# A change to a kernel

A Trainium2 kernel in raw Bass. Each change is traced through the code before it is run; then its result is given, and at the end why.

## The inputs

From the reference program:

~~~python
D_MODEL = 2048
BATCH = 1
SEQ = 256
DEPTH = 1
MIX_WIDTH = D_MODEL
DIFF_WIDTH = MIX_WIDTH // 2
MLA_WIDTH = MIX_WIDTH - DIFF_WIDTH
DH_DIFF = 64
DV_DIFF = 2 * DH_DIFF
H_DIFF = DIFF_WIDTH // DV_DIFF
QK_NOPE = 128
QK_ROPE = 64
QK_HEAD = QK_NOPE + QK_ROPE
V_MLA = 128
H_MLA = MLA_WIDTH // V_MLA
Q_LORA = 512
KV_LORA = 256
ROPE_THETA = 10000.0
D_FF = ((8 * D_MODEL + 3 * 256 - 1) // (3 * 256)) * 256
REL_BUCKETS = 32
REL_MAX_DIST = 128
Q_BLOCK = 128
EPS = 1e-6
Q_DIFF_COLS = H_DIFF * 2 * DH_DIFF
K_DIFF_COLS = H_DIFF * 2 * DH_DIFF
V_DIFF_COLS = H_DIFF * DV_DIFF
IN_COLS = Q_DIFF_COLS + K_DIFF_COLS + V_DIFF_COLS + Q_LORA + KV_LORA + QK_ROPE
MIX_WIDTH_2 = D_MODEL
GROUP_WIDTH = MIX_WIDTH_2 // 4
HEAD_DIM = 128
N_HEADS_PER_MIXER = GROUP_WIDTH // HEAD_DIM
CHUNK = 128
SHORT_CONV = 3
CONFORMER_CONV = 31
POOL_WINDOWS = (2, 4, 8, 16)
POOL_GROUP = GROUP_WIDTH // len(POOL_WINDOWS)
D_FF_2 = ((8 * D_MODEL // 3 + 255) // 256) * 256
PLE_DIM = 256
def setup_inputs(seed=0):
    out = dict(first_inputs(seed))
    for name, value in second_inputs(seed + 1).items():
        if name != "x":
            out[name + "_2"] = value
    return out
def setup_inputs(seed=0):
    import zlib
    import numpy as np
    out = dict(_drawn_inputs(seed))
    spreads = {}
    factors = {'g_norm1': 8.0,
     'g_q_diff': 8.0,
     'g_k_diff': 8.0,
     'lambda_vecs': 8.0,
     'g_subln': 24.021,
     'g_q_a': 8.0,
     'g_kv_a': 8.0,
     'g_q_mla': 8.0,
     'g_k_mla': 8.0,
     'g_norm2': 7.48,
     'sgu_ln_g_2': 49.6,
     'sgu_ln_b_2': 200.0,
     'sgu_b_2': 37.192,
     'cf_conv_b_2': 86.373,
     'cf_ln_g_2': 200.0,
     'cf_ln_b_2': 200.0,
     'norm_ple_g_2': 200.0,
     'norm_mix_g_2': 5.242,
     'pool_w_2': 3.689,
     'pool_scale_2': 8.0,
     'norm_ffn_g_2': 8.0,
     'p_2': 8.0,
     'w_ple_gate_2': 8.0,
     'w_ple_proj_2': 8.0}
    for name, (base, spread) in spreads.items():
        noise = np.random.default_rng([zlib.crc32(name.encode()), seed]).standard_normal(out[name].shape)
        drawn = base * np.exp(spread * noise) if base else spread * noise
        out[name] = __import__('jax').numpy.asarray(drawn.astype(out[name].dtype))
    for name, factor in factors.items():
        out[name] = (out[name] * factor).astype(out[name].dtype)
    return out
~~~

## The kernel

This version passes the check below. Parts that the changes do not touch are left out, as marked.

~~~python
import math
from contextlib import ExitStack
import concourse.bass as bass
import numpy as np
from concourse import mybir
F32 = mybir.dt.float32
F32R = mybir.dt.float32r
I32 = mybir.dt.int32
ALU = mybir.AluOpType
ACT = mybir.ActivationFunctionType
AX = mybir.AxisListType
P = 128
# ... lines 13 to 15 left out
KT = D // P
NW = 512
PK = 2
UP = KT // PK
DFF = 5632
FFN_STEPS = DFF // NW
# ... lines 22 to 43 left out
    return next(g for g in range(len(ADA_GROUPS)) if n < ADA_FIRST[g + 1])
# ... lines 45 to 69 left out
def stages():
# ... lines 71 to 73 left out
    first, n = {}, 0
    for name, size in sizes:
        first[name] = n
        n += size
    return first, n
FIRST, PIECES = stages()
LO_DVE = FIRST["ffn1"] + AHEAD
LO_MIX, LO_POOL, LO_PLE = FIRST["in2"] + 6, FIRST["ffn2"] + UP, FIRST["ple_g"] + 6
LOW_RANGES = ((LO_DVE, True), (LO_MIX, False), (LO_POOL, True), (LO_PLE, False),
# ... lines 83 to 115 stand in the diff
IN1_WOVEN = 3
IN1_BANKS = (0, 2, 4, 2, 0, 2, 0, 2)
# ... lines 118 to 131 left out
LATE, LATE_TILES = 1, 4
# ... lines 133 to 136 left out
LEAD = 4
# ... lines 138 to 144 left out
    return next((k for k in range(b - 1, -1, -1) if aux_bank(k) == aux_bank(b)), None)
def build(nc, io):
    with ExitStack() as ctx:
# ... lines 148 to 150 left out
        def at(name, kb, shape, dt=F32):
            return nc.alloc_sbuf_tensor_at(name, shape, dt, offset=base + int(kb * 1024))
# ... lines 153 to 157 left out
        fm_hi = at("fm_hi", 68, [P, KT, S], F32R)
        fm_lo = at("fm_lo", 84, [P, KT, S], F32R)
# ... lines 160 to 219 left out
        hid_hi = at("hid_hi", 154, [P, 4, S], F32R)
        hid_lo = at("hid_lo", 158, [P, 4, S], F32R)
        last_hi = at("last_hi", 130, [P, 4, S], F32R)
        last_lo = at("last_lo", 134, [P, 4, S], F32R)
# ... lines 224 to 227 left out
        part = at("part", 16, [P, 2, 4, S])
# ... lines 229 to 245 left out
        emb_raw = [at(f"emb_raw{u}", 146 + 4 * u if u < 2 else 122 + 4 * u, [P, PK, NW]) for u in range(4)]
        emb_w_lo = [at(f"emb_w_lo{u}", 146 + 4 * u if u < 2 else 122 + 4 * u, [P, PK, NW], F32R) for u in range(4)]
        emb_w_hi = [at(f"emb_w_hi{u}", 154 + 4 * u if u < 2 else 130 + 4 * u, [P, PK, NW], F32R) for u in range(4)]
        emb_first = at("emb_first", 162, [P, TT, D])
# ... lines 250 to 261 stand in the diff
            if f is None:
                return w_hi[:, p % SPLIT, :, :]
            k = (p - f) % FFN_HI
            return w_hi[:, (f + k) % SPLIT, :, :] if k < SPLIT else w_hi_more[k - SPLIT][:, :, :]
        emb_kept = nc.dram_tensor("emb_kept", (P, TT, D), F32, kind="Internal").ap()
# ... lines 267 to 269 left out
        ps = ctx.enter_context(nc.psum_tensor("ps", [P, 8, NW], F32))
        raw_landed = [sem(f"raw_landed{i}") for i in range(RAW)]
        hi_ready, lo_ready, pieces_used = sem("hi_ready"), sem("lo_ready"), sem("pieces_used")
# ... lines 273 to 275 left out
        unit_read, down_read = sem("unit_read"), sem("down_read")
# ... lines 277 to 294 left out
        tanh_done, hidden_ready, hidden_turned = sem("tanh_done"), sem("hidden_ready"), sem("hidden_turned")
        hid_hi_ready, hid_lo_ready = sem("hid_hi_ready"), sem("hid_lo_ready")
# ... lines 297 to 309 left out
        form_summed, form_hi, form_lo, form_used = sem("form_summed"), sem("form_hi"), sem("form_lo"), sem("form_used")
        sum_copied, drain_step, drained = sem("sum_copied"), sem("drain_step"), sem("drained")
        gate_read, up_read = sem("gate_read"), sem("up_read")
        mixed_raw, mixed_hi_ready, mixed_lo_ready = sem("mixed_raw"), sem("mixed_hi_ready"), sem("mixed_lo_ready")
# ... lines 314 to 349 left out
        def sp_ffn(sp, piece, name, g_view, u_view, d_view, between=None):
# ... lines 351 to 355 left out
            with sp.Fori(0, FFN_STEPS - 1) as i:
                for m in range(24):
                    p = i * 24 + f + 16 + m
                    slot = (f + 16 + m) % RAW
                    if m < 16:
                        part, j = step_source(m)
# ... lines 362 to 450 left out
        def act_block2(env, operand_hi, squares_x, operand_while):
            act, split, splits, split_body = env
# ... lines 453 to 550 left out
            for u in range(4):
# ... lines 552 to 560 left out
                for t in range(TT):
                    if u == 3 and t == 0:
                        act.wait_ge(first_tile, 2)
                    elif u == 3:
                        act.wait_ge(pieces_used, PIECES)
# ... lines 566 to 571 left out
            def scaled(t, first, end):
                act.activation(result[:, t, first:end], result[:, t, first:end], ACT.Copy, scale=x_rstd[:, t:t + 1]).then_inc(last_act, 1)
# ... lines 574 to 581 left out
        def act_ffn(env, name, done, operand_while):
            act, split, splits, split_body = env
            f = FIRST[name]
            a, before = f + 2 * UP, FFN_STEPS - 1 if done else 0
# ... lines 586 to 591 left out
                last.then_inc(tanh_done, 1)
# ... lines 593 to 642 stand in the diff
                operand_while(p, 2, 8, AUX["ple"], col_b[:, 16:32])
# ... lines 644 to 646 left out
        def _(act):
            def split(p, like, rounds, width=NW):
                slot = like % RAW
                act.wait_ge(raw_landed[slot], rounds)
                if like >= SPLIT:
                    act.wait_ge(pieces_used, p + (hi_free(like) - like))
                act.activation(hi_tile(like)[:, :, 0:width], raw[:, slot, :, 0:width], ACT.Copy).then_inc(hi_ready, 1)
# ... lines 654 to 656 left out
            def split_body(i, a, body, which):
                for m in which:
                    p = a + m
                    split(i * body + p, p, i * (16 * (body // RAW)) + 16 * (p // RAW + 1))
# ... lines 661 to 672 left out
            def squares_x(before, u):
                act.wait_ge(x_cols, before + u + 1)
# ... lines 675 to 746 left out
            for u in range(7):
# ... lines 748 to 752 left out
                dst, n = (q_mla, u) if u < 3 else (kv_mla, u - 3)
# ... lines 754 to 874 left out
        def pool_block2(pool, rests, rest_loop):
# ... lines 876 to 881 left out
            pool.tensor_tensor(mix_lo[:, 4:8, :], part[:, 0, :, :], mix_hi[:, 4:8, :], ALU.subtract).then_inc(part_lo, 1)
            pool_ffn(rests, rest_loop, pool, "ffn2", LO_POOL - FIRST["ffn2"], True)
            rests(FIRST["ple_g"] + AHEAD, LO_PLE)
# ... lines 885 to 897 stand in the diff
        def _(pool):
# ... lines 899 to 940 left out
            def rests(a, b, width=NW):
                for p in range(a, min(b, PIECES)):
                    rest(p, p, width)
            def rest_loop(i, a, body, which):
                for m in which:
                    rest(i * body + a + m, a + m)
# ... lines 947 to 965 left out
        def dve_block2(env):
# ... lines 967 to 978 left out
            def drained(banks):
# ... lines 980 to 1147 left out
            def final_tile(t):
# ... lines 1149 to 1154 left out
                dve.sem_inc(rstd_ready, 1)
# ... lines 1156 to 1159 left out
            for u in range(4):
                cols = slice(u * NW, (u + 1) * NW)
                lows(min(FIRST["ple_g"] + UP * (u + 1) + AHEAD, PIECES))
                for t in range(TT):
# ... lines 1164 to 1166 left out
                    if t == TT - 1:
                        dve.sem_inc(unit_read, 1)
# ... lines 1169 to 1176 left out
                    link(last)
        def dve_ffn(env, name, done, next_gain):
# ... lines 1179 to 1196 stand in the diff
                    for t in range(TT):
                        last = dve.scalar_tensor_tensor(hidden[:, t, :], silu_t[:, t, :], x_gate[:, t:t + 1], up[:, t, :], ALU.mult, ALU.mult)
                else:
                    last = dve.scalar_tensor_tensor(hidden[:, :, :], silu_t[:, :, :], 0.5, up, ALU.mult, ALU.mult)
                last.then_inc(hidden_ready, 1)
            def silu_first():
# ... lines 1203 to 1205 left out
                dve.sem_inc(gate_read, 1)
            def hidden_first():
                dve.wait_ge(pieces_used, a)
                if done:
# ... lines 1210 to 1216 stand in the diff
                dve.wait_ge(gate_read, i + done + 2)
            def silu(i):
# ... lines 1219 to 1233 stand in the diff
                dve.tensor_tensor(sums[:, 2, :], ps[:, 5, :], sums[:, 1, :], ALU.subtract).then_inc(drain_step, 1)
                dve.wait_ge(drain_step, i * 2 + 2 * before + 2)
# ... lines 1236 to 1242 stand in the diff
            def landed(i, m):
                p = a + m
                dve.wait_ge(raw_landed[p % RAW], i * (16 * (24 // RAW)) + 16 * (p // RAW + 1))
            def low(i, m):
# ... lines 1247 to 1289 stand in the diff
                dve.wait_ge(down_read, LEAD + m - 3)
                cols, to = slice(d * NW, (d + 1) * NW), x if done else ungated
                for t in range(TT):
                    last = dve.tensor_tensor(to[:, t, cols], ps[:, 4 + 2 * (d % 2) + t, :], to[:, t, cols], ALU.add)
                last.then_inc(down_read, 1)
            def settle(d):
                cols = slice(d * NW, (d + 1) * NW)
                dve.wait_ge(down_read, LEAD + (FFN_STEPS - 3) * 4 + d + 1)
                link(dve.tensor_tensor(ungated[:, :, cols], ungated[:, :, cols], gate2[:, cols].unsqueeze(1).to_broadcast([P, TT, NW]), ALU.mult))
                link(dve.tensor_tensor(x[:, :, cols], x[:, :, cols], ungated[:, :, cols], ALU.add))
            def gated_add(d, b, n, m):
# ... lines 1301 to 1306 left out
                dve.wait_ge(down_read, LEAD + m - 3)
                for t in range(TT):
                    last = dve.tensor_tensor(x[:, t, cols], ps[:, b + t, :], x[:, t, cols], ALU.add)
                last.then_inc(down_read, 1)
            def add_gated(i, d):
                dve.wait_ge(pieces_used, i * 24 + a + 18 + 2 * d)
                gated_add(d, 4 + 2 * (d % 2), d + 1, i * 4 + 4 * done + d)
            def add_last(d, end):
                m = 4 * (done + FFN_STEPS - 1) + d
                dve.wait_ge(pieces_used, end)
                gated_add(d, 2 * ((d + 1) % 2), 4 + d + 1, m)
                dve.wait_ge(down_read, LEAD + m + 1)
                dve.sem_inc(x_cols, 1)
            def step_body(i, last=False):
                drain_forms(i)
                hidden_lo(i + done + 1)
                if last:
                    settle(0)
                    settle(1)
                gate_sums(i)
                silu(i)
                if last:
                    settle(2)
                    settle(3)
# ... lines 1331 to 1351 stand in the diff
                if d:
                    env["operand_lo"](fm_hi, fm_lo, next_gain, 2 * d, 2 * d - 2)
            env["operand_lo"](fm_hi, fm_lo, next_gain, 8, 6)
        @block.vector
        def _(dve):
            counts = {"step": 0, "aux": 0, "stage": OPERANDS["cq"], "low": LO_MIX}
            def link(ins):
                counts["step"] += 1
                ins.then_inc(step, 1)
                dve.wait_ge(step, counts["step"])
# ... lines 1362 to 1438 left out
            def modulation1(e):
# ... lines 1440 to 1442 left out
                dve.sem_inc(aux_drained, 1)
# ... lines 1444 to 1451 left out
            def h1_lo(k):
                dve.wait_ge(stage_hi, k + 1)
                dve.tensor_tensor(fm_lo[:, 2 * k:2 * k + 2, :], fm_t[:, 2 * k:2 * k + 2, :], fm_hi[:, 2 * k:2 * k + 2, :],
                                  ALU.subtract).then_inc(stage_lo, 1)
# ... lines 1456 to 1458 left out
            def copy_unit(r, end, dst, width=NW, scale=None, bank=None):
                dve.wait_ge(pieces_used, end)
                for t in range(TT):
                    src = ps[:, (2 * (r % 2) if bank is None else bank) + t, 0:width]
                    if scale is None:
                        last = dve.tensor_copy(dst(t), src)
                    else:
                        last = dve.tensor_scalar(dst(t), src, scale[:, t:t + 1], None, ALU.mult)
                last.then_inc(unit_read, 1)
# ... lines 1468 to 1474 stand in the diff
            dve.tensor_copy(c_wide[:, :, :], c_act[:, :].unsqueeze(2).to_broadcast([P, KT, 32])).then_inc(c_ready, 1)
            dve.wait_ge(sumsq_act, 1)
            mean_to_rstd(2, D)
            dve.sem_inc(rstd_ready, 1)
# ... lines 1479 to 1500 left out
            for a in range(2):
                link(dve.scalar_tensor_tensor(lam_junk[:, :], lam_rows[:, 2 * a, :], 1.0, lam_rows[:, 2 * a + 1, :],
                                              ALU.mult, ALU.mult, accum_out=lam[:, 2 + a:3 + a]))
                dve.sem_inc(lam_ready, 1)
# ... lines 1505 to 1735 left out
        def pe_block2(env, counts):
# ... lines 1737 to 1827 left out
            pe.wait_ge(down_read, LEAD + 2 * 4 * FFN_STEPS - 1)
# ... lines 1829 to 1834 left out
        def pe_ffn(env, name, done, units, aux_before, operand_after):
            pe, product = env["pe"], env["product"]
            f = FIRST[name]
            a, before = f + 2 * UP, FFN_STEPS - 1 if done else 0
            def gate_first():
                banks, early = (ps[:, 0, :], ps[:, 1, :]), range(LATE_TILES)
                pe.wait_ge(unit_read, units)
                product(fm_hi, fm_lo, KT, f, banks, NW, f, operand_after, part=early)
                if done:
                    env["turn_x"](4, 3)
# ... lines 1845 to 1851 stand in the diff
                        last = pe.transpose(ps[:, bank + k // 2, k % 2 * S + t * P:k % 2 * S + (t + 1) * P],
                                            hidden[:, t, k * P:(k + 1) * P], ident[:, :])
                last.then_inc(hidden_turned, 1)
            def low_wait(i, m):
                by_dve, count = low_count(a + m)
                pe.wait_ge(lo_dve if by_dve else lo_ready, i * LOWS_A_STEP[by_dve] + count)
# ... lines 1858 to 1861 left out
            def piece_tiles(m, kt):
                return hi_tile(a + m)[:, kt, :], w_lo[:, (a + m) % RAW, kt, :]
            def conventional(i, m, k):
                part, j = CONVENTIONAL[k]
                low_wait(i, m)
                for e in range(PK):
# ... lines 1868 to 1875 stand in the diff
            def form(bank, operands, weights, start, stop):
                for e in range(PK):
                    h, l = operands(e)
                    wh, wl = weights(e)
                    last = three_passes(ps[:, bank, :], h, l, wh, wl, start and e == 0, stop and e == PK - 1)
# ... lines 1881 to 1926 stand in the diff
                    b = 4 + 2 * (d % 2)
                    for kt in range(4):
                        m = 16 + 2 * d + kt // PK
                        if kt % PK == 0:
                            low_wait(i, m)
                        wh, wl = piece_tiles(m, kt % PK)
                        for t in range(TT):
                            last = three_passes(ps[:, b + t, :], hid_hi[:, kt, t * P:(t + 1) * P], hid_lo[:, kt, t * P:(t + 1) * P],
                                                wh, wl, kt == 0, kt == 3)
                        if kt % PK == PK - 1:
                            last.then_inc(pieces_used, 1)
# ... lines 1938 to 1951 stand in the diff
            for d in range(4):
                if d >= 2:
                    pe.wait_ge(down_read, LEAD + m + d - 1)
# ... lines 1955 to 1959 left out
        def _(pe):
            counts = {"aux": 0}
            def fill():
                b = counts["aux"]
                counts["aux"] += 1
                before = aux_before(b)
                if before is not None:
                    pe.wait_ge(aux_drained, before + 1)
# ... lines 1968 to 2006 left out
            def unit_by_tiles(r, hi, lo, p, late):
                early = KT - PK * late
# ... lines 2009 to 2059 left out
            def in1(p):
                r, j = in1_piece(p)
                bank, width = IN1_BANKS[r], in1_width(p)
                product(fm_hi, fm_lo, KT, p - j, (ps[:, bank, :], ps[:, bank + 1, :]), width, operand_after=OPERANDS["h1"],
                        part=range(PK * j, PK * j + PK))
# ... lines 2065 to 2248 left out
    for first, end, part in ADA_GROUPS:
# ... lines 2250 to 2303 left out
~~~

## The check

Each version is built for the chip and then run in the instruction-level simulator with its race detector on. The run must end, and the outputs must be finite and agree with the reference within bounds. A version can fail by a data race, a semaphore race, a deadlock, NaN or inf, wrong values, a read of memory that it has not written, or a refusal by the build. The simulator fills memory that was never written with NaN and refuses most reads of bytes that still belong to an earlier tile. The race detector takes semaphore waits and drains, with what follows from them, as order. Queue order serves between TensorE's matmuls and transposes, except in the row-tile case below; on another engine it does not order a compute instruction's write after an earlier compute instruction's read, whatever the distance. It also counts as data races, when nothing orders them, two engines on one PSUM bank and 32-partition quadrant, reads included; two matmuls from different row tiles of one tiling mode into one bank and quadrant; and two Pool instructions in which different Q7 cores both read or both write the same 16 partitions, the cores being counted from each operand's start partition. A wait on an engine's compute instruction covers its earlier compute instructions. Most reads of SBUF or PSUM bytes last written under another tensor's name are refused, padding included.

## Change 1, to the kernel above

~~~diff
--- before.py
+++ after.py
@@ -83,33 +83,38 @@
               (PIECES, True))
 FFN_PIECES = FFN_STEPS * (2 * UP + 4 * 2)
 FFN_HI = 6
-CONVENTIONAL = [(part, j) for part in (0, 1) for j in range(2, UP)]
-STEP_ORDER = [("c", 0), ("b11", 0), ("c", 1), ("sum_u", 0), ("sum_v", 0), ("b22", 0), ("c", 2), ("sum_w", 0), ("b21", 0), ("c", 3),
-              ("sum_z", 0)] + [("c", k) for k in range(4, len(CONVENTIONAL))]
-STEP_PIECES = [item for item in STEP_ORDER if item[0] not in ("sum_u", "sum_w", "sum_z")]
-M_C0, M_B11, M_C1, M_V, M_B22, M_C2, M_B21, M_C3 = range(8)
-LOW_FIRST = M_C3 + 1
-GATE_END = 1 + STEP_PIECES.index(("c", UP - 3))
-TURN_AFTER = ("c", 4)
-SUMS = {"sum_u": 0, "sum_w": 1, "sum_z": 2}
+GROUPS = 2
+CONVENTIONAL = [(part, j) for part in (1, 0) for j in range(2 * GROUPS, UP)]
+STEP_ORDER = (("c", 0), ("b11", 0), ("u", 0), ("v", 0), ("b22", 0), ("c", 1), ("w", 0), ("b21", 0), ("z", 0), ("c", 2),
+              ("b11", 1), ("u", 1), ("v", 1), ("c", 3), ("b22", 1), ("w", 1), ("c", 4), ("b21", 1), ("z", 1), ("c", 5), ("c", 6), ("c", 7))
+STEP_PIECES = [item for item in STEP_ORDER if item[0] not in ("u", "w", "z")]
+STEP_SUMS = [item for item in STEP_ORDER if item[0] in ("u", "v", "w", "z")]
+TURN_AFTER = ("b11", 0)
+def at_piece(kind, k):
+    return STEP_PIECES.index((kind, k))
+def sum_place(kind, k):
+    return {"u": 3 * k, "w": 1, "z": 2}[kind]
 def step_source(m):
     kind, k = STEP_PIECES[m]
-    return {"c": CONVENTIONAL[k], "b11": (0, 2 * k), "sum_v": (1, 2 * k), "b22": (1, 2 * k + 1), "b21": (0, 2 * k + 1)}[kind]
+    return CONVENTIONAL[k] if kind == "c" else {"b11": (0, 2 * k), "v": (1, 2 * k), "b22": (1, 2 * k + 1), "b21": (0, 2 * k + 1)}[kind]
 def ffn_first(p):
     return next((FIRST[name] for name in ("ffn1", "ffn2") if FIRST[name] <= p < FIRST[name] + FFN_PIECES), None)
 def hi_free(p):
     f = ffn_first(p)
     return p + 1 - (FFN_HI if f is not None and p - f >= FFN_HI else SPLIT)
+SUMMED = (("u", 0), ("v", 0), ("w", 0), ("z", 0), ("u", 1), ("v", 1), ("w", 1), ("z", 1))
+USED = [item for item in STEP_ORDER if item[0] in ("u", "w", "z")]
+POOL_LOWS = (11, 13, 14, 15, 16, 17)
 def low_by_dve(p):
     f = ffn_first(p)
     if f is not None and f + 2 * UP <= p < f + FFN_PIECES - UP:
-        return M_B11 <= (p - f - 2 * UP) % 24 <= M_C3
+        return (p - f - 2 * UP) % 24 not in POOL_LOWS
     return next(by_dve for end, by_dve in LOW_RANGES if p < end)
 LOW_COUNTS, low_totals = [], {True: 0, False: 0}
 for low_piece in range(PIECES):
     low_totals[low_by_dve(low_piece)] += 1
     LOW_COUNTS.append((low_by_dve(low_piece), low_totals[low_by_dve(low_piece)]))
-LOWS_A_STEP = {True: M_C3, False: 24 - M_C3}
+LOWS_A_STEP = {True: 24 - len(POOL_LOWS), False: len(POOL_LOWS)}
 def low_count(p):
     return LOW_COUNTS[p]
 IN1_ORDER = (6, 7, 0, 1, 2, 3, 4, 5)
@@ -250,12 +255,13 @@
         emb = at("emb", 162, [P, TT, D])
         ungated = at("ungated", 162, [P, TT, D])
         w_hi_more = [at(f"w_hi_more{k}", kb, [P, PK, NW], F32R) for k, kb in enumerate((178, 182, 100))]
-        sum_raw = [at(f"sum_raw{k}", 16 + 4 * k, [P, PK, NW]) for k in range(3)]
-        sum_w_lo = [at(f"sum_w_lo{k}", 16 + 4 * k, [P, PK, NW], F32R) for k in range(3)]
-        sum_w_hi = [at(f"sum_w_hi{k}", kb, [P, PK, NW], F32R) for k, kb in enumerate((28, 138, 142))]
-        mixed_tiles = at("mixed_tiles", 20, [P, 4, PK, P])
-        mixed_hi = at("mixed_hi", 122, [P, 4, PK, P], F32R)
-        mixed_lo = at("mixed_lo", 126, [P, 4, PK, P], F32R)
+        sum_kb = ((16, 28), (20, 138), (24, 142), (130, 134))
+        sum_raw = [at(f"sum_raw{k}", kb[0], [P, PK, NW]) for k, kb in enumerate(sum_kb)]
+        sum_w_lo = [at(f"sum_w_lo{k}", kb[0], [P, PK, NW], F32R) for k, kb in enumerate(sum_kb)]
+        sum_w_hi = [at(f"sum_w_hi{k}", kb[1], [P, PK, NW], F32R) for k, kb in enumerate(sum_kb)]
+        mixed_tiles = [at(f"mixed_tiles{k}", (20, 24)[k], [P, 4, PK, P]) for k in range(GROUPS)]
+        mixed_hi = [at(f"mixed_hi{k}", (122, 197)[k], [P, 4, PK, P], F32R) for k in range(GROUPS)]
+        mixed_lo = [at(f"mixed_lo{k}", (126, 201)[k], [P, 4, PK, P], F32R) for k in range(GROUPS)]
         sums = at("sums", 189, [P, 4, NW])
         def hi_tile(p):
             f = ffn_first(p)
@@ -593,50 +599,69 @@
             def step_tanh(i):
                 act.wait_ge(gate_read, i + done + 2)
                 gate_tanh(i + 1, sums[:, 0:2, :])
-            def hidden_hi(n, dst=hid_hi, bank=4):
+            def hidden_hi(n, dst=hid_hi, bank=0):
                 act.wait_ge(hidden_turned, n)
                 act.activation(dst[:, :, :].rearrange("p k t -> p (k t)"), ps[:, bank:bank + 2, :].rearrange("p b t -> p (b t)"), ACT.Copy)\
                    .then_inc(hid_hi_ready, 1)
-            def sum_hi(i, k, summed):
-                act.wait_ge(form_summed, i * 4 + 4 * before + summed)
-                act.activation(sum_w_hi[k][:, :, :], sum_raw[k][:, :, :], ACT.Copy).then_inc(form_hi, 1)
-            def forms(i):
-                split_body(i, a, 24, (M_C0, M_B11))
-                sum_hi(i, 0, 1)
-                split_body(i, a, 24, (M_C1,))
-                act.wait_ge(form_summed, i * 4 + 4 * before + 2)
-                split_body(i, a, 24, (M_V, M_B22, M_C2))
-                act.wait_ge(pieces_used, i * 24 + a + M_B11 + 1)
-                act.wait_ge(hidden_ready, i + done + 1)
+            def sum_hi(i, kind, k):
+                act.wait_ge(form_summed, (i + before) * 4 * GROUPS + SUMMED.index((kind, k)) + 1)
+                q = sum_place(kind, k)
+                act.activation(sum_w_hi[q][:, :, :], sum_raw[q][:, :, :], ACT.Copy).then_inc(form_hi, 1)
+            def piece_hi(i, kind, k):
+                if kind == "v":
+                    act.wait_ge(form_summed, (i + before) * 4 * GROUPS + SUMMED.index((kind, k)) + 1)
+                split_body(i, a, 24, (at_piece(kind, k),))
+            def copy_first(i):
+                act.wait_ge(pieces_used, i * 24 + a + at_piece("b11", GROUPS - 1) + 1)
                 act.activation(sums[:, 0, :], ps[:, 4, :], ACT.Copy).then_inc(sum_copied, 1)
-                sum_hi(i, 1, 3)
-                split_body(i, a, 24, (M_B21, M_C3))
-                sum_hi(i, 2, 4)
+            def gate_up_his(i):
+                piece_hi(i, "c", 0)
+                piece_hi(i, "b11", 0)
+                sum_hi(i, "u", 0)
+                piece_hi(i, "v", 0)
+                piece_hi(i, "b22", 0)
+                piece_hi(i, "c", 1)
+                sum_hi(i, "w", 0)
+                hidden_hi(i + done + 1)
+                piece_hi(i, "b21", 0)
+                sum_hi(i, "z", 0)
+                piece_hi(i, "c", 2)
+                piece_hi(i, "b11", 1)
+                sum_hi(i, "u", 1)
+                piece_hi(i, "v", 1)
+                piece_hi(i, "c", 3)
+                piece_hi(i, "b22", 1)
+                copy_first(i)
+                sum_hi(i, "w", 1)
+                piece_hi(i, "c", 4)
+                piece_hi(i, "b21", 1)
+                sum_hi(i, "z", 1)
+                piece_hi(i, "c", 5)
+                piece_hi(i, "c", 6)
+                piece_hi(i, "c", 7)
+            def down_his(i, last=False):
+                split_body(i, a, 24, range(16, 18))
+                step_tanh(i)
+                split_body(i, a, 24, range(18, 22))
+                if last:
+                    hidden_hi(i + done + 2, last_hi)
+                split_body(i, a, 24, range(22, 24))
             splits(f + AHEAD + 2 if done else f + 2 * AHEAD, f + UP + AHEAD + 1)
             if done:
                 act.wait_ge(rstd_ready, 4)
             act.wait_ge(pieces_used, f + 8)
             gate_tanh(0, ps[:, 0:2, :])
             splits(f + UP + AHEAD + 1, f + UP + AHEAD + 3)
-            act.wait_ge(mixed_raw, 2 if done else 1)
-            act.activation(mixed_hi[:, :, :, :], mixed_tiles[:, :, :, :], ACT.Copy).then_inc(mixed_hi_ready, 1)
+            for k in range(GROUPS):
+                act.wait_ge(mixed_raw, GROUPS * (1 if done else 0) + k + 1)
+                act.activation(mixed_hi[k][:, :, :, :], mixed_tiles[k][:, :, :, :], ACT.Copy).then_inc(mixed_hi_ready, 1)
             splits(f + UP + AHEAD + 3, a)
-            forms(0)
             with act.Fori(0, FFN_STEPS - 2) as i:
-                split_body(i, a, 24, range(LOW_FIRST, 14))
-                hidden_hi(i + done + 1)
-                split_body(i, a, 24, range(14, 15))
-                step_tanh(i)
-                split_body(i, a, 24, range(15, 24))
-                forms(i + 1)
+                gate_up_his(i)
+                down_his(i)
             i = FFN_STEPS - 2
-            split_body(i, a, 24, range(LOW_FIRST, 14))
-            hidden_hi(i + done + 1)
-            split_body(i, a, 24, range(14, 15))
-            step_tanh(i)
-            split_body(i, a, 24, range(15, 22))
-            hidden_hi(i + done + 2, last_hi, 0)
-            split_body(i, a, 24, range(22, 24))
+            gate_up_his(i)
+            down_his(i, True)
             p = a + 24 * (FFN_STEPS - 1)
             splits(p, p + AHEAD)
             if done:
@@ -885,13 +910,9 @@
         def pool_ffn(rests, rest_loop, pool, name, first, done):
             f = FIRST[name]
             a, before = f + 2 * UP, FFN_STEPS - 1 if done else 0
-            rests(f + first, a + M_B11)
-            with pool.Fori(0, FFN_STEPS - 2) as i:
-                pool.wait_ge(form_lo, i * 3 + 3 * (before + 1))
-                rest_loop(i, a, 24, range(LOW_FIRST, 24 + M_B11))
-            i = FFN_STEPS - 2
-            pool.wait_ge(form_lo, i * 3 + 3 * (before + 1))
-            rest_loop(i, a, 24, range(LOW_FIRST, 24))
+            rests(f + first, a)
+            with pool.Fori(0, FFN_STEPS - 1) as i:
+                rest_loop(i, a, 24, POOL_LOWS)
             p = a + 24 * (FFN_STEPS - 1)
             rests(p, p + UP + AHEAD)
         @block.gpsimd
@@ -1179,18 +1200,19 @@
             dve, link = env["dve"], env["link"]
             f = FIRST[name]
             a, before = f + 2 * UP, FFN_STEPS - 1 if done else 0
-            def mix_operands():
+            def mix_operands(k):
                 full = sum_raw[0][:, :, :].rearrange("p k n -> p (k n)").rearrange("p (k t) -> p k t", t=S)
                 first, second = slice(0, P), slice(P, S)
-                link(dve.tensor_tensor(full, fm_hi[:, 0:4, :], fm_lo[:, 0:4, :], ALU.add))
-                link(dve.tensor_tensor(mixed_tiles[:, 1, :, :], full[:, 0:2, second], full[:, 2:4, second], ALU.subtract))
-                link(dve.tensor_tensor(mixed_tiles[:, 2, :, :], mixed_tiles[:, 1, :, :], full[:, 0:2, first], ALU.subtract))
-                dve.tensor_tensor(mixed_tiles[:, 3, :, :], full[:, 0:2, first], full[:, 0:2, second], ALU.subtract)
-                link(dve.tensor_tensor(mixed_tiles[:, 0, :, :], mixed_tiles[:, 2, :, :], full[:, 2:4, first], ALU.add))
+                mixed_tile = mixed_tiles[k]
+                link(dve.tensor_tensor(full, fm_hi[:, 4 * k:4 * k + 4, :], fm_lo[:, 4 * k:4 * k + 4, :], ALU.add))
+                link(dve.tensor_tensor(mixed_tile[:, 1, :, :], full[:, 0:2, second], full[:, 2:4, second], ALU.subtract))
+                link(dve.tensor_tensor(mixed_tile[:, 2, :, :], mixed_tile[:, 1, :, :], full[:, 0:2, first], ALU.subtract))
+                dve.tensor_tensor(mixed_tile[:, 3, :, :], full[:, 0:2, first], full[:, 0:2, second], ALU.subtract)
+                link(dve.tensor_tensor(mixed_tile[:, 0, :, :], mixed_tile[:, 2, :, :], full[:, 2:4, first], ALU.add))
                 dve.sem_inc(mixed_raw, 1)
-            def mixed_rest():
-                dve.wait_ge(mixed_hi_ready, 2 if done else 1)
-                dve.tensor_tensor(mixed_lo[:, :, :, :], mixed_tiles[:, :, :, :], mixed_hi[:, :, :, :], ALU.subtract).then_inc(mixed_lo_ready, 1)
+            def mixed_rest(k):
+                dve.wait_ge(mixed_hi_ready, GROUPS * (1 if done else 0) + k + 1)
+                dve.tensor_tensor(mixed_lo[k][:, :, :, :], mixed_tiles[k][:, :, :, :], mixed_hi[k][:, :, :, :], ALU.subtract).then_inc(mixed_lo_ready, 1)
             def hidden_of(j, up):
                 dve.wait_ge(silu_step, j + 1)
                 if done:
@@ -1210,7 +1232,7 @@
                     dve.wait_ge(hidden_turned, done)
                 hidden_of(done, ps[:, 2:4, :])
             def gate_sums(i):
-                dve.wait_ge(pieces_used, i * 24 + a + GATE_END)
+                dve.wait_ge(pieces_used, i * 24 + a + 2 * UP)
                 for t in range(TT):
                     last = dve.tensor_tensor(sums[:, t, :], ps[:, t, :], sums[:, t, :], ALU.add)
                 last.then_inc(gate_read, 1)
@@ -1219,15 +1241,16 @@
                 dve.wait_ge(tanh_done, i + done + 2)
                 dve.scalar_tensor_tensor(silu_t[:, :, :], silu_t[:, :, :], 1.0, sums[:, 0:2, :], ALU.add, ALU.mult).then_inc(silu_step, 1)
             def up_sums(i):
-                dve.wait_ge(pieces_used, i * 24 + a + 2 * UP)
+                dve.wait_ge(pieces_used, i * 24 + a + 1 + max(at_piece("b22", GROUPS - 1), at_piece("c", UP - 2 * GROUPS - 1)))
                 for t in range(TT):
                     last = dve.tensor_tensor(sums[:, 2 + t, :], ps[:, 2 + t, :], sums[:, 2 + t, :], ALU.add)
                 last.then_inc(up_read, 1)
+            def hidden_next(i):
                 dve.wait_ge(up_read, i + before + 1)
                 dve.wait_ge(hidden_turned, i + done + 1)
                 hidden_of(i + done + 1, sums[:, 2:4, :])
             def drain_forms(i):
-                dve.wait_ge(form_used, i * 3 + 3 * before + 3)
+                dve.wait_ge(form_used, (i + before + 1) * 3 * GROUPS + USED.index(("w", GROUPS - 1)) + 1)
                 dve.wait_ge(sum_copied, i + before + 1)
                 dve.tensor_tensor(sums[:, 1, :], ps[:, 7, :], sums[:, 0, :], ALU.add).then_inc(drain_step, 1)
                 dve.wait_ge(drain_step, i * 2 + 2 * before + 1)
@@ -1236,7 +1259,7 @@
                 dve.tensor_tensor(sums[:, 1, :], sums[:, 1, :], ps[:, 6, :], ALU.add)
                 dve.tensor_tensor(sums[:, 3, :], sums[:, 2, :], ps[:, 6, :], ALU.subtract).then_inc(drained, 1)
                 dve.wait_ge(drained, i + before + 1)
-            def hidden_lo(n, hi=hid_hi, lo=hid_lo, bank=4):
+            def hidden_lo(n, hi=hid_hi, lo=hid_lo, bank=0):
                 dve.wait_ge(hid_hi_ready, n)
                 dve.tensor_tensor(lo[:, :, :].rearrange("p k t -> p (k t)"), ps[:, bank:bank + 2, :].rearrange("p b t -> p (b t)"),
                                   hi[:, :, :].rearrange("p k t -> p (k t)"), ALU.subtract).then_inc(hid_lo_ready, 1)
@@ -1247,43 +1270,116 @@
                 p = a + m
                 dve.wait_ge(hi_ready, i * 24 + p + 1)
                 dve.tensor_tensor(w_lo[:, p % RAW, :, :], raw[:, p % RAW, :, :], hi_tile(p), ALU.subtract).then_inc(lo_dve, 1)
-            def sum_low(i, k):
-                dve.wait_ge(form_hi, i * 3 + 3 * before + k + 1)
-                dve.tensor_tensor(sum_w_lo[k][:, :, :], sum_raw[k][:, :, :], sum_w_hi[k][:, :, :], ALU.subtract).then_inc(form_lo, 1)
+            def sum_low(i, kind, k):
+                q = sum_place(kind, k)
+                dve.wait_ge(form_summed, (i + before) * 4 * GROUPS + SUMMED.index(("z" if kind == "w" else "w", k)) + 1)
+                dve.wait_ge(form_hi, (i + before) * 3 * GROUPS + USED.index((kind, k)) + 1)
+                dve.tensor_tensor(sum_w_lo[q][:, :, :], sum_raw[q][:, :, :], sum_w_hi[q][:, :, :], ALU.subtract).then_inc(form_lo, 1)
             def piece_raw(m):
                 return raw[:, (a + m) % RAW, :, :]
-            def summed(i, n):
-                dve.wait_ge(form_summed, i * 4 + 4 * before + n)
-            def forms(i, first=None, adds=None):
-                if adds:
-                    adds(2)
-                dve.wait_ge(form_used, i * 3 + 3 * before + 1)
-                landed(i, M_B11)
-                landed(i, M_V)
-                dve.tensor_tensor(sum_raw[0][:, :, :], piece_raw(M_B11), piece_raw(M_V), ALU.add).then_inc(form_summed, 1)
-                low(i, M_B11)
-                if adds:
-                    adds(3)
-                low(i, M_C1)
-                if first:
-                    first()
-                landed(i, M_B22)
-                dve.tensor_tensor(piece_raw(M_V), piece_raw(M_V), piece_raw(M_B22), ALU.add).then_inc(form_summed, 1)
-                summed(i, 1)
-                dve.tensor_tensor(sum_raw[1][:, :, :], sum_raw[0][:, :, :], piece_raw(M_B22), ALU.add).then_inc(form_summed, 1)
-                sum_low(i, 0)
-                summed(i, 2)
-                low(i, M_V)
-                low(i, M_B22)
-                low(i, M_C2)
-                landed(i, M_B21)
-                summed(i, 3)
-                dve.tensor_tensor(sum_raw[2][:, :, :], sum_raw[1][:, :, :], piece_raw(M_B21), ALU.add).then_inc(form_summed, 1)
-                sum_low(i, 1)
-                low(i, M_B21)
-                low(i, M_C3)
-                summed(i, 4)
-                sum_low(i, 2)
+            def summed(i, kind, k):
+                dve.wait_ge(form_summed, (i + before) * 4 * GROUPS + SUMMED.index((kind, k)) + 1)
+            def place_free(i, kind, k):
+                former = (kind, k - 1) if k and kind != "u" else (kind, k if kind == "u" else GROUPS - 1)
+                step_of = 1 if former[1] < k else 0
+                dve.wait_ge(form_used, (i + before + step_of) * 3 * GROUPS + USED.index(former) + 1)
+            def sum_u(i, k):
+                b11, b12 = at_piece("b11", k), at_piece("v", k)
+                place_free(i, "u", k)
+                landed(i, b11)
+                landed(i, b12)
+                dve.tensor_tensor(sum_raw[sum_place("u", k)][:, :, :], piece_raw(b11), piece_raw(b12), ALU.add).then_inc(form_summed, 1)
+            def sum_v(i, k):
+                b12, b22 = at_piece("v", k), at_piece("b22", k)
+                landed(i, b22)
+                dve.tensor_tensor(piece_raw(b12), piece_raw(b12), piece_raw(b22), ALU.add).then_inc(form_summed, 1)
+            def sum_w(i, k):
+                place_free(i, "w", k)
+                summed(i, "u", k)
+                landed(i, at_piece("b22", k))
+                dve.tensor_tensor(sum_raw[sum_place("w", k)][:, :, :], sum_raw[sum_place("u", k)][:, :, :], piece_raw(at_piece("b22", k)), ALU.add)\
+                   .then_inc(form_summed, 1)
+            def sum_z(i, k):
+                place_free(i, "z", k)
+                landed(i, at_piece("b21", k))
+                summed(i, "w", k)
+                dve.tensor_tensor(sum_raw[sum_place("z", k)][:, :, :], sum_raw[sum_place("w", k)][:, :, :], piece_raw(at_piece("b21", k)), ALU.add)\
+                   .then_inc(form_summed, 1)
+            def piece_low(i, kind, k):
+                needed = {"b11": "u", "v": "v", "b22": "w", "b21": "z"}.get(kind)
+                if needed:
+                    summed(i, needed, k)
+                if kind == "down":
+                    if low_by_dve(a + 16 + k):
+                        low(i, 16 + k)
+                elif low_by_dve(a + at_piece(kind, k)):
+                    low(i, at_piece(kind, k))
+            def down_lows(i, ds):
+                for d in ds:
+                    piece_low(i, "down", d)
+            def early(i, hook=None):
+                piece_low(i, "c", 0)
+                sum_u(i, 0)
+                piece_low(i, "b11", 0)
+                if hook:
+                    hook()
+                sum_v(i, 0)
+                sum_w(i, 0)
+                sum_low(i, "u", 0)
+                piece_low(i, "v", 0)
+                piece_low(i, "b22", 0)
+            def first_lows(i):
+                early(i, hidden_first)
+            def middle(i, last=False):
+                piece_low(i, "c", 1)
+                sum_z(i, 0)
+                hidden_lo(i + done + 1)
+                sum_low(i, "w", 0)
+                piece_low(i, "b21", 0)
+                sum_low(i, "z", 0)
+                piece_low(i, "c", 2)
+                sum_u(i, 1)
+                piece_low(i, "b11", 1)
+                sum_v(i, 1)
+                sum_w(i, 1)
+                sum_low(i, "u", 1)
+                piece_low(i, "v", 1)
+                piece_low(i, "c", 3)
+                piece_low(i, "b22", 1)
+                piece_low(i, "c", 4)
+                sum_z(i, 1)
+                sum_low(i, "w", 1)
+                piece_low(i, "b21", 1)
+                sum_low(i, "z", 1)
+                piece_low(i, "c", 5)
+                drain_forms(i)
+                up_sums(i)
+                piece_low(i, "c", 6)
+                piece_low(i, "c", 7)
+                down_lows(i, (0, 1))
+                gate_sums(i)
+                down_lows(i, (2,))
+                silu(i)
+                down_lows(i, (3,))
+                hidden_next(i)
+            def step_body(i):
+                middle(i)
+                down_lows(i, (4,))
+                add_step(i, 0)
+                down_lows(i, (5, 6))
+                add_step(i, 1)
+                down_lows(i, (7,))
+                add_step(i, 2)
+                early(i + 1, lambda: add_step(i, 3))
+            def last_body(i):
+                middle(i, True)
+                for d in range(4):
+                    down_lows(i, (4 + d,))
+                    (add_step if done else add_gated)(i, d)
+                    if d == 1:
+                        hidden_lo(i + done + 2, last_hi, last_lo)
+                    if not done:
+                        settle(d)
             def add_step(i, d):
                 m = i * 4 + 4 * done + d
                 dve.wait_ge(pieces_used, i * 24 + a + 18 + 2 * d)
@@ -1331,21 +1427,19 @@
                 up_sums(i)
                 for d in (0, 1):
                     (add_gated if last else add_step)(i, d)
-            mix_operands()
+            for k in range(GROUPS):
+                mix_operands(k)
             silu_first()
-            mixed_rest()
-            forms(0, hidden_first)
+            for k in range(GROUPS):
+                mixed_rest(k)
+            first_lows(0)
             if not done:
                 dve.wait_ge(emb_spilled, 16)
                 link(dve.memset(ungated[:, :, :], 0.0))
             with dve.Fori(0, FFN_STEPS - 2) as i:
                 step_body(i)
-                forms(i + 1, adds=lambda d: add_step(i, d))
             i = FFN_STEPS - 2
-            step_body(i, last=not done)
-            hidden_lo(i + done + 2, last_hi, last_lo, 0)
-            for d in (2, 3):
-                (add_step if done else add_gated)(i, d)
+            last_body(i)
             p = a + 24 * (FFN_STEPS - 1)
             for d in range(4):
                 add_last(d, p + 2 * d + 2)
@@ -1468,7 +1562,7 @@
             env = dict(dve=dve, link=link, aux=aux, rsqrt=rsqrt, mean_to_rstd=mean_to_rstd, x_norm=x_norm,
                        operand_lo=operand_lo, lows=lows, copy_unit=copy_unit, counts=counts)
             dve.sem_inc(down_read, LEAD)
-            dve.sem_inc(form_used, 1)
+            dve.sem_inc(form_used, 3 * GROUPS)
             dve.wait_ge(c_tanh_ready, 1)
             link(dve.tensor_scalar(c_tanh[:, :], c_tanh[:, :], 1.0, 0.5, ALU.add, ALU.mult))
             link(dve.tensor_tensor(c_act[:, :], c_tanh[:, :], c_in[:, :], ALU.mult))
@@ -1845,7 +1939,7 @@
                 else:
                     env["turn_y"](2, 4, 8)
                 product(fm_hi, fm_lo, KT, f, banks, NW, f, operand_after, part=range(early.stop, KT))
-            def turn_hidden(n, bank=4):
+            def turn_hidden(n, bank=0):
                 pe.wait_ge(hidden_ready, n)
                 for k in range(4):
                     for t in range(TT):
@@ -1868,8 +1962,8 @@
                     kt = PK * j + e
                     wh, wl = piece_tiles(m, e)
                     for t in range(TT):
-                        first = (k == 0 or part == 1 and t == 1 and CONVENTIONAL[k - 1][0] == 0) and e == 0
-                        final = j == UP - 1 and e == PK - 1
+                        first = k == 0 and e == 0
+                        final = (k == len(CONVENTIONAL) - 1 or part == 1 and t == 1 and j == UP - 1) and e == PK - 1
                         last = three_passes(ps[:, 2 * part + t, :], fm_hi[:, kt, t * P:(t + 1) * P], fm_lo[:, kt, t * P:(t + 1) * P],
                                             wh, wl, first, final)
                 last.then_inc(pieces_used, 1)
@@ -1881,46 +1975,52 @@
                 return last
             def plain(kt, t):
                 return lambda e: (fm_hi[:, kt + e, t * P:(t + 1) * P], fm_lo[:, kt + e, t * P:(t + 1) * P])
-            def mixture(k):
-                return lambda e: (mixed_hi[:, k, e, :], mixed_lo[:, k, e, :])
-            def sum_tiles(k):
-                return lambda e: (sum_w_hi[k][:, e, :], sum_w_lo[k][:, e, :])
-            def sum_wait(i, k):
-                pe.wait_ge(form_lo, i * 3 + 3 * before + k + 1)
+            def mixture(k, q):
+                return lambda e: (mixed_hi[k][:, q, e, :], mixed_lo[k][:, q, e, :])
+            def sum_tiles(kind, k):
+                q = sum_place(kind, k)
+                return lambda e: (sum_w_hi[q][:, e, :], sum_w_lo[q][:, e, :])
+            def sum_wait(i, kind, k):
+                pe.wait_ge(form_lo, (i + before) * 3 * GROUPS + USED.index((kind, k)) + 1)
             def gate_up(i):
-                pe.wait_ge(gate_read, i + done + 1)
                 for kind, k in STEP_ORDER:
-                    m = STEP_PIECES.index((kind, k)) if (kind, k) in STEP_PIECES else None
+                    m = at_piece(kind, k) if (kind, k) in STEP_PIECES else None
+                    opens, closes = k == 0, k == GROUPS - 1
                     if kind == "c":
+                        if k == 0:
+                            pe.wait_ge(hidden_ready, i + done + 1)
                         conventional(i, m, k)
                     elif kind == "b11":
-                        pe.wait_ge(down_read, LEAD + i * 4 + 4 * done - 1)
+                        if opens:
+                            pe.wait_ge(down_read, LEAD + i * 4 + 4 * done - 1)
                         low_wait(i, m)
-                        form(4, plain(0, 0), lambda e: piece_tiles(m, e), True, True).then_inc(pieces_used, 1)
-                    elif kind == "sum_u":
-                        sum_wait(i, 0)
-                        form(5, mixture(1), sum_tiles(0), True, True).then_inc(form_used, 1)
-                    elif kind == "sum_v":
-                        pe.wait_ge(down_read, LEAD + i * 4 + 4 * done)
+                        form(4, plain(4 * k, 0), lambda e: piece_tiles(m, e), opens, closes).then_inc(pieces_used, 1)
+                    elif kind == "u":
+                        sum_wait(i, kind, k)
+                        form(5, mixture(k, 1), sum_tiles(kind, k), opens, closes).then_inc(form_used, 1)
+                    elif kind == "v":
+                        if opens:
+                            pe.wait_ge(down_read, LEAD + i * 4 + 4 * done)
                         low_wait(i, m)
-                        form(6, mixture(3), lambda e: piece_tiles(m, e), True, True).then_inc(pieces_used, 1)
+                        form(6, mixture(k, 3), lambda e: piece_tiles(m, e), opens, closes).then_inc(pieces_used, 1)
                     elif kind == "b22":
-                        pe.wait_ge(hidden_ready, i + done + 1)
                         low_wait(i, m)
-                        form(2, mixture(0), lambda e: piece_tiles(m, e), True, False).then_inc(pieces_used, 1)
-                    elif kind == "sum_w":
-                        sum_wait(i, 1)
-                        form(7, mixture(2), sum_tiles(1), True, True).then_inc(form_used, 1)
+                        form(2, mixture(k, 0), lambda e: piece_tiles(m, e), False, False).then_inc(pieces_used, 1)
+                    elif kind == "w":
+                        sum_wait(i, kind, k)
+                        form(7, mixture(k, 2), sum_tiles(kind, k), opens, closes).then_inc(form_used, 1)
                     elif kind == "b21":
+                        if opens:
+                            pe.wait_ge(hid_lo_ready, i + done + 1)
                         low_wait(i, m)
-                        form(0, plain(2, 0), lambda e: piece_tiles(m, e), False, False).then_inc(pieces_used, 1)
+                        form(0, plain(4 * k + 2, 0), lambda e: piece_tiles(m, e), opens, False).then_inc(pieces_used, 1)
                     else:
-                        sum_wait(i, 2)
-                        form(1, plain(2, 1), sum_tiles(2), False, False).then_inc(form_used, 1)
+                        sum_wait(i, kind, k)
+                        form(1, plain(4 * k + 2, 1), sum_tiles(kind, k), opens, False).then_inc(form_used, 1)
                     if (kind, k) == TURN_AFTER:
-                        pe.wait_ge(drained, i + before + 1)
+                        pe.wait_ge(gate_read, i + done + 1)
                         turn_hidden(i + done + 1)
-                pe.wait_ge(hid_lo_ready, i + done + 1)
+                pe.wait_ge(drained, i + before + 1)
             def down(i, ds=range(4)):
                 for d in ds:
                     pe.wait_ge(down_read, LEAD + i * 4 + 4 * done + d - 1)
@@ -1938,14 +2038,15 @@
             gate_first()
             product(fm_hi, fm_lo, KT, f + UP, (ps[:, 2, :], ps[:, 3, :]), NW)
             pe.wait_ge(aux_drained, aux_before)
-            pe.wait_ge(mixed_lo_ready, 2 if done else 1)
+            pe.wait_ge(mixed_lo_ready, GROUPS * (2 if done else 1))
             with pe.Fori(0, FFN_STEPS - 2) as i:
                 gate_up(i)
                 down(i)
             i = FFN_STEPS - 2
             gate_up(i)
             down(i, range(0, 2))
-            turn_hidden(i + done + 2, 0)
+            pe.wait_ge(gate_read, i + done + 2)
+            turn_hidden(i + done + 2)
             down(i, range(2, 4))
             m, p = 4 * (done + FFN_STEPS - 1), a + 24 * (FFN_STEPS - 1)
             pe.wait_ge(hid_lo_ready, done + FFN_STEPS)
~~~

### Trace

1. Hunks in order.
- Constants: two groups, new `STEP_ORDER`, `SUMMED`, `USED`, `POOL_LOWS`; 18 DVE lows and 6 Pool lows a step.
- Tiles: fourth sum tile at 130/134 KiB; second mixed tiles at 24, 197 and 201 KiB.
- ACT: `gate_up_his`, `down_his`, `hidden_hi` on banks 0 and 1; semaphores `form_summed`, `form_hi`, `sum_copied`.
- Pool: one loop over `POOL_LOWS`, no `form_lo` wait.
- DVE at 1179 to 1242: two mixtures, `up_sums` split into `up_sums` and `hidden_next`, new `drain_forms` count.
- DVE at 1247 to 1289: `forms` replaced by `sum_*`, `piece_low`, `early`, `middle`, `step_body(i)`, `last_body`.
- DVE at 1331 to 1351: the driver calls `first_lows(0)`, the loop, `last_body(i)`.
- DVE at 1468: `form_used` seeded with 6.
- PE: flags, waits and banks of `gate_up`, `turn_hidden` on bank 0.

2. Piece numbering. `STEP_PIECES` is c0=0, b11_0=1, v0=2, b22_0=3, c1=4, b21_0=5, c2=6, b11_1=7, v1=8, c3=9, b22_1=10, c4=11, b21_1=12, c5=13, c6=14, c7=15: sixteen, as `a + 16 + m` for the down pieces needs. `POOL_LOWS` (11, 13 to 17) leaves DVE pieces 0 to 10, 12 and 18 to 23, which is 18 and matches `LOWS_A_STEP`.

3. Tiles. `sum_raw[3]` and `sum_w_hi[3]` share bytes with `last_hi` and `last_lo`. Is `last_hi` written while PE may still read the u1 tile? ACT's `hidden_hi(i + done + 2, last_hi)` waits `hidden_turned`, raised by a PE transpose issued after the last `gate_up`. Matmuls complete in program order (the Trainium skill, TensorE page), so that read is over. Whether 197 to 205 KiB is otherwise free rests on left-out lines.

4. Mixtures. `mix_operands(1)` rewrites `full` while the unlinked `mixed_tile[:, 3, :, :]` subtraction of k=0 may be reading it. The linked instruction after it is waited on, and that wait covers earlier DVE work. `sum_z` later overwrites `mixed_tiles[1]` at 24 KiB; `summed(i, "w", k)` waits on a DVE instruction issued after `mixed_rest(1)`. Ordered.

5. In-place sum. `sum_v` writes `piece_raw(b12)`, which `sum_u` read. Between them `piece_low(i, "b11", 0)` calls `summed(i, "u", 0)`, which gives the order. `sum_low` of u overwrites `sum_raw[0]`, which `sum_w` read; it waits for w's count. Both hold.

6. PSUM in `gate_up`. c0 starts banks 2 and 3 after `hidden_ready`; b22 accumulates into bank 2 with start false. b21_0 starts bank 0 and z0 bank 1 after `hid_lo_ready`; c4 to c7 add to them. Bank 2's last matmul, b22_1, has stop false; the PSUM page of the Trainium skill states that `last_mm` has no observable effect on hardware, which leaves open what the simulator makes of it. `turn_hidden` enters banks 0 and 1 after `gate_read`. These accesses are ordered.

7. Which `step_body` does the loop call? The hunk starting at old line 1247 covers 43 lines, to 1289. The next one starts at 1331. Old lines 1290 to 1330 are therefore untouched. They contain, in the printed kernel:
`def step_body(i, last=False):` with `drain_forms(i)`, `hidden_lo(i + done + 1)`, `gate_sums(i)`, `silu(i)`, and its end appears as context of the next hunk: `up_sums(i)`, then `(add_gated if last else add_step)(i, d)`.
The offsets agree: 1270+116=1386 against 1290, a shift of 96, and 1331+96=1427 as that header says. So no line of the old definition is removed.

The new `def step_body(i):` stands before `def add_step`, inside the hunk that ends there. The old one stands after `add_last`, in the same function `dve_ffn`. Python binds the later definition, so `step_body(i)` in `with dve.Fori(0, FFN_STEPS - 2) as i:` runs the old body. `middle` is then called only by `last_body`, after the loop.

8. First trip of ffn1, `before` = 0, i = 0. `first_lows(0)` runs `early`: lows of c0, b11_0, v0 and b22_0, sums u, v and w, `sum_low` of u, and `hidden_first`. It stops there. Then the memset, then the old `step_body(0)`, whose first call is `drain_forms(0)`:
`dve.wait_ge(form_used, (i + before + 1) * 3 * GROUPS + USED.index(("w", GROUPS - 1)) + 1)`, which is 6 + 4 + 1 = 11.

PE on its side: c0 passes with `hidden_ready` 1. b11_0 passes, and the turn follows with `gate_read` 1. u0 raises `form_used` from 6 to 7. v0 and b22_0 pass. Next is c1, piece 4. `low_wait` finds `by_dve` true, since 4 is not in `POOL_LOWS`, and wants the fifth DVE low of this step. DVE has done four. The fifth is `piece_low(i, "c", 1)`, the first line of `middle`, which is never issued in the loop.

PE thus stands at c1 with `form_used` at 7, while DVE waits for 11. Nobody else raises either: `form_used` comes from PE's u, w and z and the seed, and the low of piece 4 belongs to DVE alone.

9. Could another engine break it? ACT runs `gate_up_his(0)`: the hi halves of pieces 0 to 4, sum u0, sum w0 (three sums made), and `hidden_hi(1)`, since the turn followed b11_0. It then stops no later than `sum_hi(i, "z", 0)`, which waits for a fourth `form_summed`; `sum_z` too is only in `middle`. It makes no lows. Pool's loop begins with piece 11, whose `raw` and hi tile depend on PE's progress, and raises `lo_ready`, not `lo_dve`. The cycle stays.

10. Is `early(0)` able to finish, so that step 8 is what happens? `place_free(0, "u", 0)` asks 6+... with former ("u", 0): `step_of` = 0, so 0 + 0 + 1 = 1, and the seed is 6. `place_free(0, "w", 0)` has former ("w", 1): 0 + 4 + 1 = 5, also met. `landed` for pieces 1 to 3 needs raw loads whose exact slot waits are left out, but if they failed to come the outcome would still be a standstill.

11. Weighing. The overriding old `step_body` is certain on every schedule and stops ffn1 at its first loop trip: PE waits for the c1 low, DVE waits in `drain_forms`. Possible overlap at 197 to 205 KiB or at 24 KiB rests on unseen lines. Nothing printed before c1 shows a race or an unwritten read. The forecast is a hang.

Verdict before the run: it deadlocks (chance of passing: 3 in 100).

### Result

The version deadlocked.

~~~text
DeadlockException: Deadlock detected!
simulate(): machine quiescent with 31 timeline(s) still parked — deadlock:
  core 0 I-12939: parked on SemWait { wait: SyncWait { sync_type: semaphore, id: 108, ant_name: Some("pieces_used"), wait_mode: sem_ge_reg, wait_value: None, wait_reg: Some("SP_tmp_598") }, receive_overhead_ns: 0 }
  core 0 I-2045: parked on SemWait { wait: SyncWait { sync_type: semaphore, id: 208, ant_name: Some("form_summed"), wait_mode: sem_ge_reg, wait_value: None, wait_reg: Some("Activation_tmp_2042") }, receive_overhead_ns: 8 }
  core 0 I-3467: parked on SemWait { wait: SyncWait { sync_type: semaphore, id: 106, ant_name: Some("hi_ready"), wait_mode: sem_ge_reg, wait_value: None, wait_reg: Some("Pool_tmp_3464") }, receive_overhead_ns: 35 }
  core 0 I-4805: parked on SemWait { wait: SyncWait { sync_type: semaphore, id: 211, ant_name: Some("form_used"), wait_mode: sem_ge_reg, wait_value: None, wait_reg: Some("DVE_tmp_4802") }, receive_overhead_ns: 11 }
  core 0 I-9130: parked on SemWait { wait: SyncWait { sync_type: semaphore, id: 119, ant_name: Some("lo_dve"), wait_mode: sem_ge_reg, wait_value: None, wait_reg: Some("PE_tmp_9127") }, receive_overhead_ns: 29 }
[cut]
~~~

## Why change 1 failed

Another version passed the same check. Against the failing version (the hunks that bear on the fault; 5 others are left out):

~~~diff
--- before.py
+++ after.py
@@ -1413,20 +1421,6 @@
                 gated_add(d, 2 * ((d + 1) % 2), 4 + d + 1, m)
                 dve.wait_ge(down_read, LEAD + m + 1)
                 dve.sem_inc(x_cols, 1)
-            def step_body(i, last=False):
-                drain_forms(i)
-                hidden_lo(i + done + 1)
-                if last:
-                    settle(0)
-                    settle(1)
-                gate_sums(i)
-                silu(i)
-                if last:
-                    settle(2)
-                    settle(3)
-                up_sums(i)
-                for d in (0, 1):
-                    (add_gated if last else add_step)(i, d)
             for k in range(GROUPS):
                 mix_operands(k)
             silu_first()
~~~

The message parks DVE on `form_used`, PE on `lo_dve`, Activation on `form_summed` and Pool on `hi_ready`. Likely these are the first loop trip of ffn1, since the message names no source line. The change adds `def step_body(i):`, but the old `def step_body(i, last=False):` still stands later in `dve_ffn`, and Python binds the later definition. The loop therefore runs the old body, whose first call is `drain_forms(i)`. With the new count it waits for (0 + 0 + 1) * 6 + 4 + 1 = 11. The seed gives 6 and PE's u0 makes 7. PE then stands at c1 (piece 4), wanting the fifth DVE low of the step; `early` issued four, and the fifth is in `middle`, which the loop never calls. `sum_z` is there too, so Activation waits for a fourth `form_summed`.

In the passing kernel the same old body was the only definition. `forms(0, hidden_first)` ran before it and issued the DVE lows and sums PE needed to reach its count of 3.

The repair deletes the old definition, so the loop runs `middle` and then `early(i + 1, ...)`: a cure of this deadlock. The deciding rule is in the code: no engine can meet either wait. The hang page lists an unsatisfiable set of semaphore waits as a cause of hangs, so a chip would hang too (not run).

The trace in hindsight. The forecast was right, and by the right cause. Step 7 decided it: old lines 1290 to 1330 are in no hunk, so the later `step_body` wins. Step 8's numbers recount: `USED.index(("w", 1))` is 4, giving 11 against 7, and four lows against five wanted. Step 2's 16 pieces and 18 plus 6 lows hold, and so do step 10's waits of 1 and 5 against a seed of 6. The printed waits agree with steps 8 and 9 for DVE, PE and Activation. The doubt over the space at 197 to 205 KiB (step 3) and the raw loads (step 10) rested on left-out lines; since DVE is parked at `form_used`, the loads it needed in `early` did arrive.

To carry over. When a rewrite adds a function under a name the old code already uses, check that the old definition is really removed, because a later one in the same Python scope silently wins and its waits may count on calls that are gone.
